# A change to a kernel

A Trainium2 kernel in raw Bass. Each change is traced through the code before it is run; then its result is given, and at the end why.

## The inputs

From the reference program:

~~~python
D_MODEL = 1024
BATCH = 1
SEQ = 256
DEPTH = 2
HEAD_DIM = 64
SB_HEADS = 8
FOX_HEADS = 8
DSA_HEADS = 8
DSA_KV_HEADS = 2
DSA_GROUP = DSA_HEADS // DSA_KV_HEADS
IDX_HEADS = 4
IDX_DIM = 64
BRANCH_WIDTH = SB_HEADS * HEAD_DIM
N_BRANCH = 3
D_FF = 4 * D_MODEL
ROPE_THETA = 500000.0
ROT_DIM = HEAD_DIM // 4
Q_BLOCK = 128
TOPK_MAX = 256
NORM_EPS = 1e-6
COL_SIZES = (
    SB_HEADS * HEAD_DIM, SB_HEADS * HEAD_DIM, SB_HEADS * HEAD_DIM,
    FOX_HEADS * HEAD_DIM, FOX_HEADS * HEAD_DIM, FOX_HEADS * HEAD_DIM,
    FOX_HEADS,
    DSA_HEADS * HEAD_DIM, DSA_KV_HEADS * HEAD_DIM, DSA_KV_HEADS * HEAD_DIM,
    IDX_HEADS * IDX_DIM, IDX_DIM, IDX_HEADS,
    N_BRANCH * D_MODEL,
)
COL_TOTAL = sum(COL_SIZES)
COL_SPLITS = tuple(sum(COL_SIZES[:i + 1]) for i in range(len(COL_SIZES) - 1))
N_MIXERS = 2
N_EVEN = (DEPTH + 1) // 2
N_ODD = DEPTH // 2
ALPHA = (2.0 * DEPTH) ** 0.25
BETA_INIT = (8.0 * DEPTH) ** -0.25
LN_EPS = 1e-5
GDN_K_HEADS = 4
GDN_V_HEADS = 8
def setup_inputs(seed=0):
    out = dict(first_inputs(seed))
    for name, value in second_inputs(seed + 1).items():
        if name != "x":
            out[name + "_2"] = value
    return out
def setup_inputs(seed=0):
    import zlib
    import numpy as np
    out = dict(_drawn_inputs(seed))
    spreads = {}
    factors = {'a_norm_w_2': 8.0, 'b_b_in_2': 4.734, 'b_sinks_2': 8.0, 'rel_bias_2': 2.714}
    for name, (base, spread) in spreads.items():
        noise = np.random.default_rng([zlib.crc32(name.encode()), seed]).standard_normal(out[name].shape)
        drawn = base * np.exp(spread * noise) if base else spread * noise
        out[name] = jnp.asarray(drawn.astype(out[name].dtype))
    for name, factor in factors.items():
        out[name] = (out[name] * factor).astype(out[name].dtype)
    return out
~~~

## The kernel

This version passes the check below. Parts that the changes do not touch are left out, as marked.

~~~python
from contextlib import ExitStack, contextmanager
import numpy as np
# ... lines 3 to 8 stand in the diff
ACT = mybir.ActivationFunctionType
AX_X = mybir.AxisListType.X
P = 128
T = 256
NT = T // P
D = 1024
KC = D // P
DEPTH = 2
HD = 64
# ... lines 18 to 23 stand in the diff
TAKEN = -3.4e38
# ... lines 25 to 27 left out
C_COLS = 1100
D_FF = 4096
RMS_EPS, LN_EPS, GDN_EPS = 1e-6, 1e-5, 1e-6
ALPHA = (2.0 * DEPTH) ** 0.25
# ... lines 32 to 34 left out
SWA_HEADS, SWA_WINDOW = 16, 128
BUCKETS, MAX_DIST = 32, 128
FFN_DIM, EXPERT_DIM, E = 2816, 3584, 8
FB = 256
# ... lines 39 to 42 left out
def constants():
# ... lines 44 to 66 left out
    at, cols = {}, 0
    for name, a in parts.items():
        at[name] = (cols, a.shape[1])
        cols += a.shape[1]
    return np.concatenate([np.asarray(a, np.float32) for a in parts.values()], 1).copy(), at
CONSTS, CONST_AT = constants()
# ... lines 73 to 87 stand in the diff
        return s
    @contextmanager
    def semaphores(self):
        outer, self.sems = (self.scope, self.sems), []
        with ExitStack() as self.scope:
            yield self.sems
        self.scope, self.sems = outer
    def const(self, name):
        a, n = CONST_AT[name]
        return self.consts[:, a:a + n]
    def level(self, k):
        a = CONST_AT["level"][0] + k * P
# ... lines 100 to 106 stand in the diff
        if len(shape) == 3:
            v = v.rearrange("p (a b c) -> p a b c", a=shape[0], b=shape[1])
        return v, at + n
class Weights:
    def __init__(self, core, tag, slots, plan):
        self.core, self.slots, self.plan = core, slots, plan
        self.landed = [core.sem(f"{tag}_landed{i}") for i in range(slots)]
        self.tile_used = core.sem(f"{tag}_tile_used")
    def tile(self, n, chunks, cols):
        return self.core.ring[:, n % self.slots, 0:chunks * cols].rearrange("p (c n) -> p c n", c=chunks)
    def load(self, sp, n):
        chunks, parts = self.plan[n]
        cols = sum(a.shape[2] for a in parts)
        at = 0
        for i, a in enumerate(parts):
# ... lines 122 to 124 left out
            dma.then_inc(self.landed[n % self.slots], 16)
    def fill(self, sp):
        for n in range(min(self.slots, len(self.plan))):
            self.load(sp, n)
    def refill(self, sp, first, last):
        for n in range(first, last):
            if n + self.slots < len(self.plan):
                sp.wait_ge(self.tile_used, n + 1)
                self.load(sp, n + self.slots)
    def wait(self, pe, n):
        before = sum(len(self.plan[i][1]) for i in range(n % self.slots, n + 1, self.slots))
        pe.wait_ge(self.landed[n % self.slots], 16 * before)
# ... lines 137 to 143 left out
        def _(sp):
            for s in sems:
                sp.sem_clear(s)
def row_broadcast(a):
    return a.rearrange("(o n) -> o n", o=1).broadcast_to([P, a.shape[0]])
def norm_stage(core, tag, gain, shift, eps, out=None, add=None, before=None):
    nc = core.nc
    y, at = core.part(0, NT, D)
    g, at = core.part(at, D)
    b, at = core.part(at, D)
    stats, at = core.part(at, NT, 12)
    mv, at = core.part(at, NT, 2)
    rstd, at = core.part(at, NT, 1)
# ... lines 157 to 232 left out
def pair(core, n):
    return core.banks[2 * (n % 2)], core.banks[2 * (n % 2) + 1]
def projection_stage(core, tag, w, jobs, lhs=None, setup=None):
# ... lines 236 to 238 left out
    first, last = jobs[0][0], jobs[-1][0] + 1
    with nc.Block() as block:
        @block.sync
        def _(sp):
            w.refill(sp, first, last)
# ... lines 244 to 268 left out
        def _(act):
            for n, (tile, form, cols, store) in enumerate(jobs):
                act.wait_ge(w.tile_used, tile + 1)
                store(act, 0, pair(core, n)[0]).then_inc(act_stored, 1)
        @block.vector
        def _(dve):
            for n, (tile, form, cols, store) in enumerate(jobs):
                dve.wait_ge(w.tile_used, tile + 1)
                store(dve, 1, pair(core, n)[1]).then_inc(dve_stored, 1)
def copy(eng, core, out, in_):
    return eng.copy(out, in_) if eng is core.nc.scalar else eng.tensor_copy(out, in_)
# ... lines 280 to 283 left out
def keep_T(core, dst, factor=None):
# ... lines 285 to 289 left out
def keep_N(core, dst):
    def store(eng, half, bank):
        out = dst[:, half, :]
        return copy(eng, core, out, bank[:, 0:out.shape[1]])
    return store
def turn_stage(core, tag, src, dst, chunks, column=None):
# ... lines 296 to 300 left out
    steps = [(n, range(2 * n, min(2 * n + 2, chunks))) for n in range(-(-chunks // 2))]
# ... lines 302 to 318 left out
        def _(act):
            for n, cs in steps[0::2]:
                store(act, n, cs).then_inc(act_stored, 1)
        @block.vector
        def _(dve):
            for n, cs in steps[1::2]:
                store(dve, n, cs).then_inc(dve_stored, 1)
def softmax_stage(core, tag, at, heads, q, k, v, mask, out, bias=None, sink=None):
    nc = core.nc
    z, at = core.part(at, 2, TRI)
    p, at = core.part(at, 2, TRI)
    pT, at = core.part(at, 2, TRI)
    top, at = core.part(at, heads, NT)
    minus, at = core.part(at, heads, NT)
    total, at = core.part(at, heads, NT)
    extra, at = core.part(at, heads, NT)
# ... lines 335 to 428 left out
    z, at = core.part(at, 2, TRI)
    small, at = core.part(at, 2, TRI)
    sp_, at = core.part(at, 2, TRI)
    w, at = core.part(at, 2, TRI)
# ... lines 433 to 539 left out
        def _(sp):
            sp.dma_start(b, row_broadcast(b_forget)).then_inc(s["loaded"], 16)
# ... lines 542 to 548 left out
            dve.scalar_tensor_tensor(out=e, in0=u, scalar=-1.0, in1=u, op0=ALU.mult, op1=ALU.min).then_inc(s["step"], 1)
            dve.wait_ge(s["step"], 2)
            dve.tensor_scalar(u, u, -1.0, 0.0, ALU.mult, ALU.max).then_inc(s["step"], 1)
# ... lines 552 to 557 left out
        def _(act):
            act.wait_ge(s["step"], 2)
            act.activation(e, e, ACT.Exp).then_inc(s["exp"], 1)
            act.wait_ge(s["exp"], 1)
            act.activation(e, e, ACT.Ln, bias=1.0).then_inc(s["log"], 1)
# ... lines 563 to 579 left out
        def _(sp):
            sp.dma_start(pos, positions.rearrange("o (t p) -> p (o t)", p=P), allow_slow_non_contiguous=True)\
              .then_inc(s["loaded"], 16)
# ... lines 583 to 603 left out
        def _(act):
            act.wait_ge(s["done"], 1)
            act.activation(sin, sin, ACT.Sin)
            act.activation(cos, cos, ACT.Sin)
# ... lines 608 to 610 left out
    half = ROT // 2
# ... lines 612 to 634 left out
        def _(act):
            act.wait_ge(s["rotated"], 2 * NT)
            for t in range(NT):
                act.mul(flat[:, t, 0:512], proj[:, t, 8:520], HD ** -0.5)
                act.copy(flat[:, t, 768:1024], proj[:, t, 776:1032])
# ... lines 640 to 650 left out
    relu, at = core.part(at, 2, TRI)
    score, at = core.part(at, TRI)
    best, at = core.part(at, NT, 8)
    w, at = core.part(at, NT, 4)
# ... lines 655 to 702 left out
            dve.tensor_tensor(mask, mask, core.const("neg"), ALU.add)
# ... lines 704 to 714 left out
    sig, at = core.part(at, 4, BANK)
    prod, at = core.part(at, 4, BANK)
# ... lines 717 to 720 left out
        def _(sp):
            w.refill(sp, first, first + 3 * NB)
# ... lines 723 to 780 left out
def output_stage(core, tag, w, first, yT, alpha=None):
    nc = core.nc
    added = core.sem(f"{tag}_added")
    with nc.Block() as block:
        @block.sync
        def _(sp):
            w.refill(sp, first, first + 2)
        @block.tensor
        def _(pe):
            for half in range(2):
                w.wait(pe, first + half)
                wt = w.tile(first + half, KC, BW)
# ... lines 793 to 796 left out
                mm.then_inc(w.tile_used, 1)
        @block.vector
        def _(dve):
            for half in range(2):
                dve.wait_ge(w.tile_used, first + half + 1)
                for t in range(NT):
                    xs = core.x[:, t, half * BANK:(half + 1) * BANK]
                    add_to_x(dve, xs, core.banks[2 * half + t][:], alpha)
def add_to_x(dve, xs, more, alpha):
# ... lines 806 to 929 stand in the diff
    cols = [(n, n + BW) for n in range(0, 6 * BW, BW)]
    cols += [(6 * BW + j * BW, 6 * BW + min(C_COLS, (j + 1) * BW)) for j in range(3)]
    plan = [(KC, [w_in[:, :, s:e]]) for s, e in cols]
    g = 6 * BW + C_COLS
    for b in range(3):
        for half in range(2):
# ... lines 936 to 948 left out
        def _(sp):
            sp.dma_start(core.consts[:], a["consts"]).then_inc(loaded, 16)
            sp.dma_start(core.x[:], a["x"].rearrange("o (t p) d -> p (o t) d", p=P)).then_inc(loaded, 16)
            sp.wait_ge(loaded, 32)
# ... lines 953 to 956 left out
        def _(sp):
            sp.dma_start(out.rearrange("o (t p) d -> p (o t) d", p=P), core.x[:]).then_inc(stored, 16)
            sp.wait_ge(stored, 16)
def build(nc, a, out, until=9, part=None):
# ... lines 961 to 993 stand in the diff
            v = v.rearrange("p (a b c) -> p a b c", a=shape[0], b=shape[1])
        return v
# ... lines 996 to 1002 stand in the diff
                     + [(4 + h, "N", BW, keep_N(core, z[:, :, h * BW:(h + 1) * BW])) for h in range(2)]
                     + [(6, "N", 16, keep_N(core, ba))])
# ... lines 1005 to 1022 left out
    o, end2 = core.part(end2, NT, D)
    assert raw_end <= 16 * (PAD + T)
# ... lines 1025 to 1031 stand in the diff
    gdn_scan_stage(core, S, qkT, kv, kbg, kdec, qd, kb[:, 0:8, :], kb[:, 8:16, :], TT[:, 0:8, :], TT[:, 8:16, :], o)
    gdn_out_stage(core, a, o, z, sqo=AT.rearrange("p a b -> p (a b)"), st=core.part(end2, 16)[0],
                  nw=core.part(end2 + 16, P)[0])
    turn_stage(core, "gdn_turn", o, core.xT, KC, lambda t, c: o[:, t, c::KC])
    output_stage(core, "gdn_out", w, 7, core.xT, ALPHA)
def conv_stage(core, a, raw, conv, wload, wconv, z, ba):
    nc = core.nc
    s = {n: core.sem(f"conv_{n}") for n in ("loaded", "turned", "taps", "padded", "tap", "silu")}
    with nc.Block() as block:
        @block.sync
        def _(sp):
            sp.dma_start(wload[0:CONV * 16, :], a["a_conv_w_2"][0].rearrange("j (c p) -> (j c) p", p=P))\
              .then_inc(s["loaded"], 16)
        @block.tensor
        def _(pe):
            pe.wait_ge(s["loaded"], 16)
            pe.transpose(core.banks[0][:, 0:CONV * 16], wload[0:CONV * 16, :], core.const("ident")[0:64, 0:64])\
              .then_inc(s["turned"], 1)
        @block.vector
        def _(dve):
            dve.memset(raw[:, :, 0:PAD], 0.0).then_inc(s["padded"], 1)
# ... lines 1053 to 1082 left out
        def _(pool):
            for c in range(8):
                pool.tensor_tensor(sq[:, c, :], conv[:, c, :], conv[:, c, :], ALU.mult).then_inc(s["squares"], 1)
# ... lines 1086 to 1117 left out
        def _(sp):
            sp.dma_start(g["alog"], row_broadcast(a["a_a_log_2"][0])).then_inc(s["loaded"], 16)
            sp.dma_start(g["dt"], row_broadcast(a["a_dt_bias_2"][0])).then_inc(s["loaded"], 16)
# ... lines 1121 to 1149 left out
            then(dve.tensor_copy(g["last"], core.banks[0][:, 16:24]))
# ... lines 1151 to 1315 left out
                dve.tensor_tensor(S[:, grp[n], :], core.const("ident").rearrange("p (o m) -> p o m", o=1)
                                  .broadcast_to([P, 4, P]), B[:, n, :, :], ALU.subtract).then_inc(s["S0"], 1)
# ... lines 1318 to 1385 left out
def gdn_out_stage(core, a, o, z, sqo, st, nw):
# ... lines 1387 to 1391 left out
    with nc.Block() as block:
        @block.sync
        def _(sp):
            sp.dma_start(nw, row_broadcast(a["a_norm_w_2"][0])).then_inc(s["loaded"], 16)
        @block.gpsimd
        def _(pool):
            pool.wait_ge(s["loaded"], 16)
            for t in range(NT):
                pool.wait_ge(s["square"], t + 1)
                v = z[:, t, :].rearrange("p (h d) -> p h d", d=P)
                pool.tensor_tensor(v, v, nwb, ALU.mult).then_inc(s["gated"], 1)
        @block.scalar
        def _(act):
            for t in range(NT):
                act.activation(sqo[:, t * D:(t + 1) * D], o[:, t, :], ACT.Square).then_inc(s["square"], 1)
# ... lines 1407 to 1409 left out
        def _(dve):
            for t in range(NT):
                dve.wait_ge(s["square"], t + 1)
# ... lines 1413 to 1418 left out
            for t in range(NT):
                v = oh[:, 8 * t:8 * t + 8, :]
                dve.tensor_tensor(v, v, st[:, 8 * t:8 * t + 8].rearrange("p (h o) -> p h o", o=1)
                                  .broadcast_to([P, 8, P]), ALU.mult).then_inc(s["step"], 1)
            for t in range(NT):
# ... lines 1424 to 1482 stand in the diff
    scratch = nc.dram_tensor("band_rows", [P, SWA_HEADS, TRI], F32).ap()
    b = a["b_b_in_2"][0]
    q_dim = SWA_HEADS * HD
    with nc.Block() as block:
# ... lines 1487 to 1506 left out
        def _(pe):
            pe.wait_ge(s["loaded"], 16)
            pe.matmul(core.banks[0][0:SWA_HEADS, 0:TRI], rel[0:BUCKETS, :], core.const("bucket")[0:BUCKETS, :],
                      start=True, stop=True).then_inc(s["row"], 1)
        @block.vector
        def _(dve):
            dve.wait_ge(s["row"], 1)
            dve.tensor_tensor(rows_[0:SWA_HEADS, :], core.banks[0][0:SWA_HEADS, 0:TRI],
                              core.const("window")[0:SWA_HEADS, :], ALU.add).then_inc(s["windowed"], 1)
            dve.wait_ge(s["biases"], 16 * 5)
            dve.tensor_scalar(bq, bq, HD ** -0.5, None, ALU.mult)
def swa_stages(core, a, w, first):
    qT, at = core.part(0, 8, T)
    kT, at = core.part(at, 2, T)
# ... lines 1521 to 1529 stand in the diff
        def store(eng, half, bank):
# ... lines 1531 to 1560 left out
        def _(sp):
            sp.dma_start(r["w"], rows(a["moe_router_2"][0], KC)).then_inc(s["loaded"], 16)
            fill(sp)
# ... lines 1564 to 1608 left out
                    then(dve.tensor_scalar(r["part"][:, t, i, :], oh[:, t, i, :], weight[:, t:t + 1], None, ALU.mult))
# ... lines 1610 to 1622 left out
                then(dve.tensor_scalar(r["more"], r["busiest"], float(n * CAP), None, ALU.is_gt))
                then(dve.tensor_tensor(r["count"], r["count"], r["more"], ALU.add))
            then(dve.tensor_copy(r["rounds"], r["count"]))
            then(dve.tensor_copy(r["load"], core.banks[1][:, 2 * E:3 * E]))
            then(dve.tensor_scalar(r["loadf"], r["load"], float(SMALL_CAP), None, ALU.is_gt))
            then(dve.tensor_copy(r["large"], r["loadf"]))
def moe_plan(a, e, following):
    def plan(e):
        g, u = rows(a["moe_w_gate_2"][0, e], KC), rows(a["moe_w_up_2"][0, e], KC)
        d = a["moe_w_down_2"][0, e]
# ... lines 1633 to 1639 stand in the diff
                          ALU.is_equal).then_inc(s["picked"], 1)
# ... lines 1641 to 1647 left out
        mm = pe.transpose(core.banks[6][0:CAP, t * P:(t + 1) * P], r["weigh"][:, t, :], core.const("ident"))
# ... lines 1649 to 1656 left out
def expert_stage(core, w, e, following, large, r, acc):
    nc = core.nc
    steps = EXPERT_DIM // FB
    n_tiles = 2 * steps
    xe, yT, ye, sg, hT = r["xe"], r["yT"], r["ye"], r["sg"], r["hT"]
    s = r["sems"]
    TURN_BACK, SPREAD, TURN_NEXT, GATHER = 1, (3, 5), 7, 9
    def up(i):
        return 0 if i == 0 else 2 * i - 1
    def down(i):
        return 2 * i + 2 if i < steps - 1 else 2 * steps - 1
    with nc.Block() as block:
        @block.sync
        def _(sp):
            w.refill(sp, 0, n_tiles)
# ... lines 1672 to 1762 left out
        def _(pe):
            with pe.If(large == 0):
                pe_program(pe, SMALL_CAP)
            with pe.Else():
                pe_program(pe, CAP)
# ... lines 1768 to 1780 left out
    n_tiles = 2 * (EXPERT_DIM // FB)
# ... lines 1782 to 1793 left out
        def _(pe):
            turn_weights(pe, core, r, s)
            pe.wait_ge(s["weighT"], 1)
            gather(pe, core, r, s)
        @block.vector
        def _(dve):
            choose(dve, r, 0, s)
            dve.wait_ge(s["gathered"], 1)
            dve.tensor_copy(r["xe"][:, 4:8, :].rearrange("p a b -> p (a b)"), core.banks[7][:])
# ... lines 1803 to 1809 left out
        def _(pool):
            pool.memset(r["weighT_before"], 0.0)
            pool.memset(r["yT"], 0.0)
    tidy(core, s.values())
def round_end_stage(core, r, acc):
    s = r["sems"]
    with core.nc.Block() as block:
# ... lines 1817 to 1829 left out
        def _(act):
            act.wait_ge(s["turned_back"], 1)
            act.copy(r["ye"][:, 0:BANK], core.banks[6][:]).then_inc(s["ye"], 1)
# ... lines 1833 to 1842 left out
        def _(pool):
            pool.tensor_scalar(r["rank"], r["rank"], float(-CAP), None, ALU.add)
            pool.tensor_scalar(r["load"], r["load"], float(-CAP), None, ALU.add).then_inc(s["picked"], 1)
            pool.wait_ge(s["picked"], 1)
            pool.tensor_scalar(r["loadf"], r["load"], float(SMALL_CAP), None, ALU.is_gt).then_inc(s["picked"], 1)
# ... lines 1848 to 1850 left out
def moe_stages(core, a):
    nc = core.nc
    at = 0
    r = {"slot": core.const("slot")}
    acc, at = core.part(at, NT, D)
    for name, shape in (("w", (KC, E)), ("logits", (NT, E)), ("top", (NT, 8)), ("index", (NT, 8)), ("indexf", (NT, 8)),
# ... lines 1857 to 1860 left out
                        ("xe", (KC, CAP)), ("yT", (KC, CAP)), ("ye", (D,)), ("sg", (2, 2 * CAP)), ("hT", (2, 2, CAP))):
# ... lines 1862 to 1868 stand in the diff
    rounds = nc.values_load(r["rounds"][0:1, 0:1], min_val=1, max_val=ROUNDS,
                            skip_runtime_bounds_check_because="a sum of ROUNDS comparisons, the first always true")
    with nc.Fori(0, rounds):
        round_start_stage(core, r)
        with nc.Fori(0, E) as e:
            following = (e + 1) % E
# ... lines 1875 to 1879 left out
        round_end_stage(core, r, acc)
# ... lines 1881 to 1887 stand in the diff
            dve.tensor_copy(core.x[:, 0, :], acc[:, 0, :])
        @block.scalar
        def _(act):
# ... lines 1891 to 1902 stand in the diff
                            lambda n: (2, [rows_by_chunk(d[n * FB:(n + 1) * FB, :])]))
        swa_first = len(mid.plan)
# ... lines 1905 to 1910 left out
        ln_g, ln_b = a["ln_g_2"], a["ln_b_2"]
        with core.nc.Block() as block:
# ... lines 1913 to 1933 stand in the diff
    nc = bacc.Bacc("TRN2", target_bir_lowering=False, num_devices=1)
    arrays, args = {}, {}
    for name, value in [*inputs.items(), ("consts", CONSTS)]:
        value = np.ascontiguousarray(value)
        arrays[f"in_{name}"] = value
        args[name] = nc.dram_tensor(f"in_{name}", value.shape, mybir.dt.from_np(value.dtype),
                                    kind="ExternalInput").ap()
# ... lines 1941 to 1944 left out
~~~

## The check

Each version is built for the chip and then run in the instruction-level simulator with its race detector on. The run must end, and the outputs must be finite and agree with the reference within bounds. A version can fail by a data race, a semaphore race, a deadlock, NaN or inf, wrong values, a read of memory that it has not written, or a refusal by the build. The simulator fills memory that was never written with NaN and refuses most reads of bytes that still belong to an earlier tile. The race detector takes semaphore waits and drains, with what follows from them, as order. Queue order serves between TensorE's matmuls and transposes, except in the row-tile case below; on another engine it does not order a compute instruction's write after an earlier compute instruction's read, whatever the distance. It also counts as data races, when nothing orders them, two engines on one PSUM bank and 32-partition quadrant, reads included; two matmuls from different row tiles of one tiling mode into one bank and quadrant; and two Pool instructions in which different Q7 cores both read or both write the same 16 partitions, the cores being counted from each operand's start partition. A wait on an engine's compute instruction covers its earlier compute instructions. Most reads of SBUF or PSUM bytes last written under another tensor's name are refused, padding included.

## Change 1, to the kernel above

~~~diff
--- before.py
+++ after.py
@@ -3,6 +3,7 @@
 import concourse.bass as bass
 from concourse import mybir
 F32 = mybir.dt.float32
+F32R = mybir.dt.float32r
 I32 = mybir.dt.int32
 U32 = mybir.dt.uint32
 ALU = mybir.AluOpType
@@ -18,6 +19,8 @@
 BW = 512
 BANK = 512
 SLOT = KC * BW
+SLOTS = 6
+ARENA = 15232
 TRI = 3 * P
 NEG = -1.0e30
 MASKED = -3.0e38
@@ -73,15 +76,19 @@
 class Core:
     def __init__(self, nc, ctx):
         self.nc, self.ctx = nc, ctx
-        self.ring = self.sbuf("ring", [P, 7, SLOT])
+        self.ring = self.sbuf("ring", [P, SLOTS, SLOT])
         self.consts = self.sbuf("consts", [P, CONSTS.shape[1]])
         self.x = self.sbuf("x", [P, NT, D])
         self.xT = self.sbuf("xT", [P, KC, T])
-        self.arena = self.sbuf("arena", [P, 15232])
         self.banks = [ctx.enter_context(nc.psum_tensor(f"bank{i}", [P, BANK], F32)) for i in range(8)]
         self.scope, self.sems = ctx, []
     def sbuf(self, name, shape, dt=F32):
         return self.ctx.enter_context(self.nc.sbuf_tensor(name, shape, dt))[:]
+    @contextmanager
+    def scratch(self, name):
+        with self.nc.sbuf_tensor(f"{name}_arena", [P, ARENA], F32) as arena:
+            self.arena = arena[:]
+            yield
     def sem(self, name):
         s = self.scope.enter_context(self.nc.semaphore(name))
         self.sems.append(s)
@@ -100,7 +107,7 @@
         return self.consts[:, a:a + P]
     def part(self, at, *shape):
         n = int(np.prod(shape))
-        assert at + n <= 15232, (at, n)
+        assert at + n <= ARENA, (at, n)
         v = self.arena[:, at:at + n]
         if len(shape) == 2:
             v = v.rearrange("p (a b) -> p a b", a=shape[0])
@@ -806,124 +813,208 @@
     if alpha is None:
         return dve.tensor_tensor(xs, more, xs, ALU.add)
     return dve.scalar_tensor_tensor(out=xs, in0=xs, scalar=alpha, in1=more, op0=ALU.mult, op1=ALU.add)
-def down_products(pe, core, h, wt, chunks, first, last):
-    for t in range(NT):
-        for half in range(2):
-            for c in range(chunks):
-                mm = pe.matmul(core.banks[4 + 2 * t + half][:], h[:, c, t * P:(t + 1) * P],
-                               wt[:, c, half * BANK:(half + 1) * BANK], start=(first and c == 0),
-                               stop=(last and c == chunks - 1))
-    return mm
-def relu2_stage(core, tag, w, first):
-    nc = core.nc
-    n_f = D_FF // BW
-    r, at = core.part(0, 2, SLOT // 4)
-    hT, at = core.part(at, 2, SLOT // 4)
-    h4 = [hT[:, i, :].rearrange("p (c t) -> p c t", t=T) for i in range(2)]
-    s = {n: core.sem(f"{tag}_{n}") for n in ("relu", "square", "down")}
-    def up(i):
-        return first + (0 if i == 0 else 2 * i - 1)
-    def down(i):
-        return first + (2 * i + 2 if i < n_f - 1 else 2 * n_f - 1)
-    with nc.Block() as block:
-        @block.sync
-        def _(sp):
-            w.refill(sp, first, first + 2 * n_f)
-        @block.tensor
-        def _(pe):
-            for i in range(n_f + 1):
-                if i < n_f:
-                    w.wait(pe, up(i))
-                    if i >= 2:
-                        pe.wait_ge(s["relu"], 2 * (i - 1))
-                    wt = w.tile(up(i), KC, BW)
-                    for half, bank in enumerate(pair(core, i)):
-                        for f in range(2 * half, 2 * half + 2):
-                            for c in range(KC):
-                                mm = pe.matmul(bank[:, (f % 2) * T:(f % 2 + 1) * T], wt[:, c, f * P:(f + 1) * P],
-                                               core.xT[:, c, :], start=(c == 0), stop=(c == KC - 1))
-                    mm.then_inc(w.tile_used, 1)
-                if i >= 1:
-                    w.wait(pe, down(i - 1))
-                    pe.wait_ge(s["square"], 2 * i)
-                    down_products(pe, core, h4[(i - 1) % 2], w.tile(down(i - 1), BW // P, D), BW // P,
-                                  i == 1, i == n_f).then_inc(w.tile_used, 1)
-        @block.scalar
-        def _(act):
-            for i in range(n_f):
-                act.wait_ge(w.tile_used, up(i) + 1 - first + first)
+def mlp_stage(core, tag, w, first, steps, gated, alpha=None):
+    nc = core.nc
+    chunks = 2 if gated else BW // P
+    n_tiles = 2 * steps
+    ups = [0] + [2 * i - 1 for i in range(1, steps)]
+    downs = [2 * i + 2 for i in range(steps - 1)] + [n_tiles - 1]
+    role = {n: ("up", i) for i, n in enumerate(ups)}
+    role.update({n: ("down", i) for i, n in enumerate(downs)})
+    n_units = 2 * n_tiles
+    yields = (1,) if gated else (0, 1)
+    names = ("x_high", "x_low", "weight_high", "weight_low", "unit_used", "active", "product", "hidden_high",
+             "hidden_low")
+    s = {n: core.sem(f"{tag}_{n}") for n in names}
+    def hidden_count(i, half):
+        return len(yields) * i + yields.index(half) + 1
+    with ExitStack() as memory:
+        def sbuf(name, shape, dt):
+            return memory.enter_context(nc.sbuf_tensor(f"{tag}_{name}", shape, dt))[:]
+        high, low = sbuf("high", [P, 2, SLOT // 2], F32R), sbuf("low", [P, 2, SLOT // 2], F32R)
+        xh, xl = sbuf("xh", [P, KC, T], F32R), sbuf("xl", [P, KC, T], F32R)
+        hh, hl = sbuf("hh", [P, 2, chunks, T], F32R), sbuf("hl", [P, 2, chunks, T], F32R)
+        hidden = sbuf("hidden", [P, 2, len(yields), BANK], F32)
+        def raw(u):
+            n, half = divmod(u, 2)
+            if role[n][0] == "up":
+                return w.tile(first + n, KC, BW)[:, :, half * 2 * P:(half + 1) * 2 * P]
+            return w.tile(first + n, chunks, D)[:, :, half * BANK:(half + 1) * BANK]
+        def unit(buffers, u):
+            _, k, cols = raw(u).shape
+            return buffers[:, u % 2, 0:k * cols].rearrange("p (k n) -> p k n", k=k)
+        def hidden_piece(i, half):
+            return hidden[:, i % 2, yields.index(half), :]
+        def split_piece(buffer, i, half):
+            c = 2 * yields.index(half)
+            return buffer[:, i % 2, c:c + 2, :].rearrange("p a b -> p (a b)")
+        def pending(u, behind):
+            v = u - behind
+            if 0 <= v < n_units and role[v // 2][0] == "up":
+                return role[v // 2][1], v % 2
+            return None
+        with nc.Block() as block:
+            @block.sync
+            def _(sp):
+                for n in range(n_tiles):
+                    sp.wait_ge(s["weight_low"], 2 * (n + 1))
+                    sp.sem_inc(w.tile_used, 1)
+                    if first + n + w.slots < len(w.plan):
+                        w.load(sp, first + n + w.slots)
+            @block.tensor
+            def _(pe):
+                def passes(u, stationary_is_weight):
+                    return ((unit(high, u), False), (unit(high, u), True), (unit(low, u), False))
+                for u in range(n_units):
+                    n, half = divmod(u, 2)
+                    kind, i = role[n]
+                    pe.wait_ge(s["weight_high"], u + 1)
+                    if kind == "up":
+                        bank = pair(core, i)[half]
+                        if i >= 2:
+                            if half in yields and gated:
+                                pe.wait_ge(s["product"], hidden_count(i - 2, half))
+                            else:
+                                pe.wait_ge(s["active"], i - 1 if gated else hidden_count(i - 2, half))
+                        for f in range(2):
+                            for j, (wt, x_low) in enumerate(passes(u, True)):
+                                if u == 0 and f == 0 and j < 2:
+                                    pe.wait_ge(s["x_low" if x_low else "x_high"], 2)
+                                if j == 2 and f == 0:
+                                    pe.wait_ge(s["weight_low"], u + 1)
+                                for c in range(KC):
+                                    mm = pe.matmul(bank[:, f * T:(f + 1) * T], wt[:, c, f * P:(f + 1) * P],
+                                                   (xl if x_low else xh)[:, c, :], start=(j == 0 and c == 0),
+                                                   stop=(j == 2 and c == KC - 1))
+                    else:
+                        pe.wait_ge(s["hidden_low"], hidden_count(i, yields[-1]))
+                        for t in range(NT):
+                            for j, (wt, h_low) in enumerate(passes(u, False)):
+                                if j == 2 and t == 0:
+                                    pe.wait_ge(s["weight_low"], u + 1)
+                                for c in range(chunks):
+                                    mm = pe.matmul(core.banks[4 + 2 * t + half][:],
+                                                   (hl if h_low else hh)[:, i % 2, c, t * P:(t + 1) * P], wt[:, c, :],
+                                                   start=(i == 0 and j == 0 and c == 0),
+                                                   stop=(i == steps - 1 and j == 2 and c == chunks - 1))
+                    mm.then_inc(s["unit_used"], 1)
+            @block.scalar
+            def _(act):
+                for u in range(n_units + 1):
+                    if u < n_units:
+                        if u % 2 == 0:
+                            w.wait(act, first + u // 2)
+                        if u >= 2:
+                            act.wait_ge(s["unit_used"], u - 1)
+                        act.copy(unit(high, u), raw(u)).then_inc(s["weight_high"], 1)
+                    if u == 0:
+                        for k in range(2):
+                            act.copy(xh[:, 4 * k:4 * k + 4, :], core.xT[:, 4 * k:4 * k + 4, :]).then_inc(s["x_high"], 1)
+                    step = pending(u, 2)
+                    if step is not None:
+                        i, half = step
+                        act.wait_ge(s["unit_used"], u - 1)
+                        if not gated or half == 0:
+                            if i >= 2:
+                                act.wait_ge(s["hidden_low"], hidden_count(i - 2, yields[-1] if gated else half))
+                            act.activation(hidden_piece(i, yields[0] if gated else half), pair(core, i)[half][:],
+                                           ACT.Silu if gated else ACT.Relu).then_inc(s["active"], 1)
+                    step = pending(u, 3)
+                    if step is not None and step[1] in yields:
+                        i, half = step
+                        act.wait_ge(s["product"], hidden_count(i, half))
+                        if i >= 2:
+                            act.wait_ge(s["unit_used"], 2 * (downs[i - 2] + 1))
+                        act.copy(split_piece(hh, i, half), hidden_piece(i, half)).then_inc(s["hidden_high"], 1)
+            @block.vector
+            def _(dve):
+                for u in range(n_units + 1):
+                    if u < n_units:
+                        dve.wait_ge(s["weight_high"], u + 1)
+                        dve.tensor_tensor(unit(low, u), raw(u), unit(high, u), ALU.subtract)\
+                           .then_inc(s["weight_low"], 1)
+                    if u == 0:
+                        for k in range(2):
+                            dve.wait_ge(s["x_high"], k + 1)
+                            c = slice(4 * k, 4 * k + 4)
+                            dve.tensor_tensor(xl[:, c, :], core.xT[:, c, :], xh[:, c, :], ALU.subtract)\
+                               .then_inc(s["x_low"], 1)
+                    step = pending(u, 2)
+                    if step is not None and step[1] in yields:
+                        i, half = step
+                        h = hidden_piece(i, half)
+                        if gated:
+                            dve.wait_ge(s["unit_used"], u - 1)
+                            dve.wait_ge(s["active"], i + 1)
+                            other = pair(core, i)[half][:]
+                        else:
+                            dve.wait_ge(s["active"], hidden_count(i, half))
+                            other = h
+                        dve.tensor_tensor(h, h, other, ALU.mult).then_inc(s["product"], 1)
+                    step = pending(u, 3)
+                    if step is not None and step[1] in yields:
+                        i, half = step
+                        dve.wait_ge(s["hidden_high"], hidden_count(i, half))
+                        dve.tensor_tensor(split_piece(hl, i, half), hidden_piece(i, half), split_piece(hh, i, half),
+                                          ALU.subtract).then_inc(s["hidden_low"], 1)
                 for half in range(2):
-                    if i >= 2:
-                        act.wait_ge(s["square"], 2 * (i - 2) + half + 1)
-                    act.activation(r[:, i % 2, half * BANK:(half + 1) * BANK], pair(core, i)[half][:], ACT.Relu)\
-                       .then_inc(s["relu"], 1)
-        @block.vector
-        def _(dve):
-            for i in range(n_f):
-                for half in range(2):
-                    dve.wait_ge(s["relu"], 2 * i + half + 1)
-                    if i >= 2:
-                        dve.wait_ge(w.tile_used, down(i - 2) + 1)
-                    v = r[:, i % 2, half * BANK:(half + 1) * BANK]
-                    dve.tensor_tensor(hT[:, i % 2, half * BANK:(half + 1) * BANK], v, v, ALU.mult)\
-                       .then_inc(s["square"], 1)
-            dve.wait_ge(w.tile_used, down(n_f - 1) + 1)
-            for t in range(NT):
-                for half in range(2):
-                    xs = core.x[:, t, half * BANK:(half + 1) * BANK]
-                    add_to_x(dve, xs, core.banks[4 + 2 * t + half][:], None)
+                    dve.wait_ge(s["unit_used"], n_units - 1 + half)
+                    for t in range(NT):
+                        xs = core.x[:, t, half * BANK:(half + 1) * BANK]
+                        add_to_x(dve, xs, core.banks[4 + 2 * t + half][:], alpha)
 def mlp_plan(steps, up, down):
     plan = [up(0)]
     for i in range(1, steps):
         plan += [up(i), down(i - 1)]
     return plan + [down(steps - 1)]
 def layer(core, a, w, i):
-    nc = core.nc
-    norm_stage(core, "mix_norm", a["g_mix"][i], None, RMS_EPS, before=w.fill)
-    brT = [None] * 3
-    at = 0
-    for b in range(3):
-        brT[b], at = core.part(at, BW // P, T)
-    br, at = core.part(at, NT, BW)
-    qT, at = core.part(at, 4, T)
-    kT, at = core.part(at, 4, T)
-    v, at = core.part(at, NT, BW)
-    projection_stage(core, "a_proj", w, [(0, "T", BW, keep_T(core, qT, HD ** -0.5)), (1, "T", BW, keep_T(core, kT)),
-                                         (2, "N", BW, keep_N(core, v))])
-    stick_stage(core, "stick", at, qT, kT, v, br)
-    turn_stage(core, "a_turn", br, brT[0], BW // P)
-    def c_cols(j):
-        return core.cproj[:, :, j * BW:min(C_COLS, (j + 1) * BW)]
-    projection_stage(core, "bc_proj", w, [(3, "T", BW, keep_T(core, qT, HD ** -0.5)), (4, "T", BW, keep_T(core, kT)),
-                                          (5, "N", BW, keep_N(core, v))]
-                     + [(6 + j, "N", c_cols(j).shape[2], keep_N(core, c_cols(j))) for j in range(3)])
-    cum, at2 = core.part(at, T)
-    tmp, at2 = core.part(at2, 40)
-    decay_stage(core, "decay", core.cproj[:, :, 0:8], a["b_forget"][i], cum, tmp)
-    def head_rows(x, chunk=lambda h: h // 2):
-        return lambda h: x[HD * (h % 2):HD * (h % 2) + HD, chunk(h), :]
-    softmax_stage(core, "forget", at2, 8, head_rows(qT), head_rows(kT),
-                  lambda h, j: v[:, j, h * HD:(h + 1) * HD], lambda h, t: core.const("neg")[:, P * t:P + 2 * P * t], br,
-                  bias=(lambda h: core.const("ident")[0:8, h:h + 1].broadcast_to([8, P]), cum[0:8, :]))
-    turn_stage(core, "b_turn", br, brT[1], BW // P)
-    at = 3 * (BW // P) * T + NT * BW
-    flat, end = core.part(at, NT, 9 * P)
-    tmp, end = core.part(end, 320)
-    rope_stage(core, "rope", core.cproj, flat, core.cos, core.sin, tmp)
-    cT, end = core.part(end, 9, T)
-    turn_stage(core, "c_fold", flat, cT, 9)
-    mask, free = core.part(at, TRI)
-    indexer_stage(core, "index", free, cT, core.cproj[:, :, 1096:1100], mask)
-    softmax_stage(core, "sparse", end, 8, head_rows(cT), head_rows(cT, lambda h: 4 + h // 4),
-                  lambda h, j: core.cproj[:, j, 648 + HD * (h // 4):648 + HD * (h // 4) + HD],
-                  lambda h, t: mask[:, P * t:P + 2 * P * t], br)
-    turn_stage(core, "c_turn", br, brT[2], BW // P)
-    y, at = core.part(3 * (BW // P) * T, NT, D)
-    gate_stage(core, "gate", at, w, 9, brT, y)
-    turn_stage(core, "y_turn", y, core.xT, KC, lambda t, c: y[:, t, c::KC])
-    output_stage(core, "mix_out", w, 18, core.xT)
-    norm_stage(core, "mlp_norm", a["g_mlp"][i], None, RMS_EPS)
-    relu2_stage(core, "mlp", w, 20)
+    with core.scratch("mixer"), core.nc.sbuf_tensor("cproj", [P, NT, C_COLS], F32) as cproj:
+        core.cproj = cproj[:]
+        norm_stage(core, "mix_norm", a["g_mix"][i], None, RMS_EPS, before=w.fill)
+        brT = [None] * 3
+        at = 0
+        for b in range(3):
+            brT[b], at = core.part(at, BW // P, T)
+        br, at = core.part(at, NT, BW)
+        qT, at = core.part(at, 4, T)
+        kT, at = core.part(at, 4, T)
+        v, at = core.part(at, NT, BW)
+        projection_stage(core, "a_proj", w, [(0, "T", BW, keep_T(core, qT, HD ** -0.5)), (1, "T", BW, keep_T(core, kT)),
+                                             (2, "N", BW, keep_N(core, v))])
+        stick_stage(core, "stick", at, qT, kT, v, br)
+        turn_stage(core, "a_turn", br, brT[0], BW // P)
+        def c_cols(j):
+            return core.cproj[:, :, j * BW:min(C_COLS, (j + 1) * BW)]
+        projection_stage(core, "bc_proj", w, [(3, "T", BW, keep_T(core, qT, HD ** -0.5)), (4, "T", BW, keep_T(core, kT)),
+                                              (5, "N", BW, keep_N(core, v))]
+                         + [(6 + j, "N", c_cols(j).shape[2], keep_N(core, c_cols(j))) for j in range(3)])
+        cum, at2 = core.part(at, T)
+        tmp, at2 = core.part(at2, 40)
+        decay_stage(core, "decay", core.cproj[:, :, 0:8], a["b_forget"][i], cum, tmp)
+        def head_rows(x, chunk=lambda h: h // 2):
+            return lambda h: x[HD * (h % 2):HD * (h % 2) + HD, chunk(h), :]
+        softmax_stage(core, "forget", at2, 8, head_rows(qT), head_rows(kT),
+                      lambda h, j: v[:, j, h * HD:(h + 1) * HD], lambda h, t: core.const("neg")[:, P * t:P + 2 * P * t], br,
+                      bias=(lambda h: core.const("ident")[0:8, h:h + 1].broadcast_to([8, P]), cum[0:8, :]))
+        turn_stage(core, "b_turn", br, brT[1], BW // P)
+        at = 3 * (BW // P) * T + NT * BW
+        flat, end = core.part(at, NT, 9 * P)
+        tmp, end = core.part(end, 320)
+        rope_stage(core, "rope", core.cproj, flat, core.cos, core.sin, tmp)
+        cT, end = core.part(end, 9, T)
+        turn_stage(core, "c_fold", flat, cT, 9)
+        mask, free = core.part(at, TRI)
+        indexer_stage(core, "index", free, cT, core.cproj[:, :, 1096:1100], mask)
+        softmax_stage(core, "sparse", end, 8, head_rows(cT), head_rows(cT, lambda h: 4 + h // 4),
+                      lambda h, j: core.cproj[:, j, 648 + HD * (h // 4):648 + HD * (h // 4) + HD],
+                      lambda h, t: mask[:, P * t:P + 2 * P * t], br)
+        turn_stage(core, "c_turn", br, brT[2], BW // P)
+        y, at = core.part(3 * (BW // P) * T, NT, D)
+        gate_stage(core, "gate", at, w, 9, brT, y)
+        turn_stage(core, "y_turn", y, core.xT, KC, lambda t, c: y[:, t, c::KC])
+        output_stage(core, "mix_out", w, 18, core.xT)
+        norm_stage(core, "mlp_norm", a["g_mlp"][i], None, RMS_EPS)
+    mlp_stage(core, "mlp", w, 20, D_FF // BW, gated=False)
     tidy(core, core.sems)
 def layer_plan(a, i):
     w_in = rows(a["w_in"][i], KC)
@@ -961,33 +1052,35 @@
     ctx = ExitStack()
     with ctx:
         core = Core(nc, ctx)
-        core.cproj = core.sbuf("cproj", [P, NT, C_COLS])
         core.cos = core.sbuf("cos", [P, NT, ROT // 2])
         core.sin = core.sbuf("sin", [P, NT, ROT // 2])
         start_stage(core, a)
-        tmp, _ = core.part(0, 36)
-        angles_stage(core, a["positions"], core.cos, core.sin, tmp)
+        with core.scratch("start"):
+            tmp, _ = core.part(0, 36)
+            angles_stage(core, a["positions"], core.cos, core.sin, tmp)
         if until != 2:
             with core.semaphores():
                 first = Weights(core, "layer", 6, None)
                 with nc.Fori(0, DEPTH) as i:
                     first.plan = layer_plan(a, i)
                     layer(core, a, first, i)
-            norm_stage(core, "final", a["g_final"], None, RMS_EPS, out=core.x)
+            with core.scratch("final"):
+                norm_stage(core, "final", a["g_final"], None, RMS_EPS, out=core.x)
         else:
             turn_stage(core, "dbg", core.x, core.xT, KC, lambda t, c: core.x[:, t, c::KC])
         if until > 1:
             second_block(core, a, part)
         end_stage(core, out)
-def gdn_stages(core, a, w):
-    nc = core.nc
-    free = core.ring[:, 2:7, :].rearrange("p a b -> p (a b)")
-    at = [0]
-    def extra(*shape):
+def gdn_stages(core, a, w, more):
+    nc = core.nc
+    free = {"slot0": core.ring[:, 0, :], "slots3-5": core.ring[:, 3:SLOTS, :].rearrange("p a b -> p (a b)"),
+            "more": more}
+    at = {name: 0 for name in free}
+    def extra(*shape, where="slots3-5"):
         n = int(np.prod(shape))
-        v = free[:, at[0]:at[0] + n]
-        at[0] += n
-        assert at[0] <= 5 * SLOT
+        assert at[where] + n <= free[where].shape[1]
+        v = free[where][:, at[where]:at[where] + n]
+        at[where] += n
         if len(shape) == 2:
             v = v.rearrange("p (a b) -> p a b", a=shape[0])
         if len(shape) == 3:
@@ -996,7 +1089,7 @@
     raw, end = core.part(0, 16, PAD + T)
     z, end = core.part(end, NT, D)
     ba, end = core.part(end, NT, 16)
-    conv = extra(16, T)
+    conv = extra(16, T, where="slot0")
     def keep_raw(c0):
         return keep_T(core, raw[:, c0:c0 + 4, PAD:PAD + T])
     projection_stage(core, "gdn_proj", w, [(c, "T", BW, keep_raw(4 * c)) for c in range(4)]
@@ -1025,7 +1118,7 @@
     beta = ba[:, :, 0:8]
     gdn_decay_stage(core, a, ba, beta, g, kv, kbg, kdec)
     AT, S, TT, qkT, kb = extra(16, P), extra(16, P), extra(16, P), extra(16, P), extra(16, P)
-    W, B, DT = extra(4, 4, P), extra(4, 4, P), extra(4, 4, P)
+    W, B, DT = extra(4, 4, P), extra(4, 4, P, where="more"), extra(4, 4, P, where="more")
     gdn_scores_stage(core, conv, beta, g, kb, qd, DT, AT, qkT)
     gdn_inverse_stage(core, AT, S, TT, W, B)
     vn, vn1 = kb, W.rearrange("p a b c -> p (a b) c")
@@ -1424,59 +1517,6 @@
                 dve.wait_ge(s["step"], t + 1)
                 dve.wait_ge(s["gated"], t + 1)
                 dve.tensor_tensor(o[:, t, :], o[:, t, :], z[:, t, :], ALU.mult)
-def swiglu_stage(core, tag, w, first, steps):
-    nc = core.nc
-    sg, at = core.part(0, 2, BW)
-    hT, at = core.part(at, 2, BW)
-    s = {n: core.sem(f"{tag}_{n}") for n in ("silu", "hidden")}
-    def up(i):
-        return first + (0 if i == 0 else 2 * i - 1)
-    def down(i):
-        return first + (2 * i + 2 if i < steps - 1 else 2 * steps - 1)
-    with nc.Block() as block:
-        @block.sync
-        def _(sp):
-            w.refill(sp, first, first + 2 * steps)
-        @block.tensor
-        def _(pe):
-            for i in range(steps + 1):
-                if i < steps:
-                    w.wait(pe, up(i))
-                    if i >= 2:
-                        pe.wait_ge(s["hidden"], i - 1)
-                    wt = w.tile(up(i), KC, 2 * FB)
-                    for half, bank in enumerate(pair(core, i)):
-                        for f in range(2):
-                            for c in range(KC):
-                                mm = pe.matmul(bank[:, f * T:(f + 1) * T], wt[:, c, (2 * half + f) * P:(2 * half + f + 1) * P],
-                                               core.xT[:, c, :], start=(c == 0), stop=(c == KC - 1))
-                    mm.then_inc(w.tile_used, 1)
-                if i >= 1:
-                    w.wait(pe, down(i - 1))
-                    pe.wait_ge(s["hidden"], i)
-                    h = hT[:, (i - 1) % 2, :].rearrange("p (c t) -> p c t", t=T)
-                    down_products(pe, core, h, w.tile(down(i - 1), 2, D), 2, i == 1, i == steps)\
-                        .then_inc(w.tile_used, 1)
-        @block.scalar
-        def _(act):
-            for i in range(steps):
-                act.wait_ge(w.tile_used, up(i) + 1)
-                if i >= 2:
-                    act.wait_ge(s["hidden"], i - 1)
-                act.activation(sg[:, i % 2, :], pair(core, i)[0][:], ACT.Silu).then_inc(s["silu"], 1)
-        @block.vector
-        def _(dve):
-            for i in range(steps):
-                dve.wait_ge(s["silu"], i + 1)
-                if i >= 2:
-                    dve.wait_ge(w.tile_used, down(i - 2) + 1)
-                dve.tensor_tensor(hT[:, i % 2, :], sg[:, i % 2, :], pair(core, i)[1][:], ALU.mult)\
-                   .then_inc(s["hidden"], 1)
-            dve.wait_ge(w.tile_used, down(steps - 1) + 1)
-            for t in range(NT):
-                for half in range(2):
-                    xs = core.x[:, t, half * BANK:(half + 1) * BANK]
-                    add_to_x(dve, xs, core.banks[4 + 2 * t + half][:], ALPHA)
 def swa_bias_stage(core, a, rows_, bias, rel, bq, bk, bv, sink):
     nc = core.nc
     s = {n: core.sem(f"band_{n}") for n in ("loaded", "row", "windowed", "stored", "biases", "done", "scaled")}
@@ -1521,9 +1561,9 @@
     v, at = core.part(at, NT, P)
     bias, at = core.part(at, SWA_HEADS, T)
     out, at = core.part(at, NT, D)
+    small, at = core.part(at, 160)
     rows_, _ = core.part(at, TRI)
     rel, end = core.part(at + TRI, SWA_HEADS)
-    small = core.cproj[:, 0, :]
     bq, bk, bv, sink = small[:, 0:8], small[:, 8:10], small[:, 16:144], small[:, 144:160]
     swa_bias_stage(core, a, rows_, bias, rel, bq, bk, bv, sink)
     def with_bias(dst, cols, c0, factor):
@@ -1633,7 +1673,7 @@
         return mlp_plan(EXPERT_DIM // FB,
                         lambda n: (KC, [g[:, :, n * FB:(n + 1) * FB], u[:, :, n * FB:(n + 1) * FB]]),
                         lambda n: (2, [rows_by_chunk(d[n * FB:(n + 1) * FB, :])]))
-    return plan(e) + plan(following)[0:7]
+    return plan(e) + plan(following)[0:SLOTS]
 def choose(dve, r, e, s):
     for t in range(NT):
         dve.tensor_scalar(r["pick"][:, t, :], r["slot"], r["rank"][:, t, bass.ds(e, 1)], None,
@@ -1862,7 +1902,7 @@
         r[name], at = core.part(at, *shape)
     r["index"], r["rounds"] = r["index"].bitcast(U32), r["rounds"].bitcast(I32)
     r["large"] = r["large"].bitcast(I32)
-    w = Weights(core, "moe", 7, moe_plan(a, 0, 0))
+    w = Weights(core, "moe", SLOTS, moe_plan(a, 0, 0))
     router_stage(core, a, r, acc, w.fill)
     s = r["sems"] = {n: core.sem(f"moe_{n}") for n in ("picked", "weighed", "gathered", "weigh_turned", "weighT", "silu",
                                                        "hidden", "turned_back", "ye", "spread", "added")}
@@ -1881,7 +1921,7 @@
     with nc.Block() as block:
         @block.sync
         def _(sp):
-            for n in range(7):
+            for n in range(w.slots):
                 sp.wait_ge(w.landed[n], 16 * len(w.plan[n][1]))
         @block.vector
         def _(dve):
@@ -1891,12 +1931,12 @@
             act.copy(core.x[:, 1, :], acc[:, 1, :])
 def second_block(core, a, part=None):
     with core.semaphores():
-        gdn = Weights(core, "gdn", 7, None)
+        gdn = Weights(core, "gdn", SLOTS, None)
         w_in = rows(a["a_w_in_2"][0], KC)
         w_out = rows(a["a_w_out_2"][0], KC)
         edges = [(c, min(c + BW, 3088)) for c in range(0, 3088, BW)]
         gdn.plan = [(KC, [w_in[:, :, s:e]]) for s, e in edges] + [(KC, [w_out[:, :, h * BW:(h + 1) * BW]]) for h in range(2)]
-        mid = Weights(core, "mid", 7, None)
+        mid = Weights(core, "mid", SLOTS, None)
         g, u = rows(a["ffn_w_gate_2"][0], KC), rows(a["ffn_w_up_2"][0], KC)
         d = a["ffn_w_down_2"][0]
         mid.plan = mlp_plan(FFN_DIM // FB, lambda n: (KC, [g[:, :, n * FB:(n + 1) * FB], u[:, :, n * FB:(n + 1) * FB]]),
@@ -1913,21 +1953,24 @@
             @block.sync
             def _(sp):
                 gdn.fill(sp)
-        gdn_stages(core, a, gdn)
-        norm_stage(core, "ln00", ln_g[0, 0], ln_b[0, 0], LN_EPS, out=core.x, before=mid.fill)
+        with core.scratch("gdn"), core.nc.sbuf_tensor("gdn_more", [P, SLOT], F32) as more:
+            gdn_stages(core, a, gdn, more[:])
+            norm_stage(core, "ln00", ln_g[0, 0], ln_b[0, 0], LN_EPS, out=core.x, before=mid.fill)
         if part == "gdn":
             return
-        swiglu_stage(core, "ffn", mid, 0, FFN_DIM // FB)
-        norm_stage(core, "ln01", ln_g[0, 1], ln_b[0, 1], LN_EPS, out=core.x)
-        if part == "ffn":
-            return
-        swa_stages(core, a, mid, swa_first)
-        norm_stage(core, "ln10", ln_g[1, 0], ln_b[1, 0], LN_EPS, out=core.x)
+        mlp_stage(core, "ffn", mid, 0, FFN_DIM // FB, gated=True, alpha=ALPHA)
+        with core.scratch("swa"):
+            norm_stage(core, "ln01", ln_g[0, 1], ln_b[0, 1], LN_EPS, out=core.x)
+            if part == "ffn":
+                return
+            swa_stages(core, a, mid, swa_first)
+            norm_stage(core, "ln10", ln_g[1, 0], ln_b[1, 0], LN_EPS, out=core.x)
         if part == "swa":
             return
         tidy(core, core.sems)
-    moe_stages(core, a)
-    norm_stage(core, "ln11", ln_g[1, 1], ln_b[1, 1], LN_EPS, out=core.x)
+    with core.scratch("moe"):
+        moe_stages(core, a)
+        norm_stage(core, "ln11", ln_g[1, 1], ln_b[1, 1], LN_EPS, out=core.x)
 def kernel(**inputs):
     import concourse.bacc as bacc
     from concourse.bass_utils import run_bass_kernel_spmd
~~~

### Trace

1. Diff in order.
   - `F32R`, `SLOTS = 6` and `ARENA` are added. The ring goes from 7 slots to 6.
   - `arena` becomes a scoped tensor, one name per scope.
   - `relu2_stage` and `swiglu_stage` become `mlp_stage`: buffers high, low, xh, xl, hh, hl and hidden, nine semaphores, banks 0-7.
   - `layer` scopes `cproj`.
   - `gdn_stages` draws extras from slot 0, slots 3-5 and `more`.
   - swa `small` moves into the arena.
   - `moe_plan` appends `[0:SLOTS]`, the moe `Weights` takes `SLOTS`, and its final wait covers `w.slots`.
   - gdn and mid take 6 slots.

2. Space, per partition. Ring 98304, x 8192, xT 8192, cos and sin 128: 114816 B plus consts.
   - The mlp stage adds high/low 32768, xh/xl 16384, hh/hl 16384 and hidden 8192, which is 73728.
   - The gdn scope adds 60928 + 16384 = 77312, so 192128 plus consts.
   - The old total was 114688 + 16384 + 60928 + 8800 + 128 = 200928 plus consts, and it fitted. The new peak is smaller.

3. gdn ring. There are 7 input tiles and 2 output tiles. `refill(sp, 0, 7)` loads tile 6 into slot 0, tile 7 into slot 1 and tile 8 into slot 2.
   - `conv` takes 16*256 = 4096 elements of slot 0, written after the projection block has used tile 6.
   - Slots 3-5 hold 12288: AT, S, TT, qkT and kb are 10240, and W is 2048, so exactly full.
   - B and DT fill `more` with 4096. The old sum 20480 = 5*4096 shows that the omitted lines hold no further `extra`.

4. mlp shapes. An up unit is 8*256 = 2048. A down unit is 4*512 = 2048, or 2*512 = 1024 when gated. `split_piece` is 2*256 = 512, one bank. For gated, unit half 0 is gate and half 1 is up, matching `[g, u]` in the plan.

5. mlp order, D_FF: steps 8, 32 units. Tiles run up0, up1, down0, up2, down1 and so on.
   - u=0: ACT writes high[0], DVE writes low[0], and PE waits for `weight_high` 1, `x_high` 2, `x_low` 2 and `weight_low` 1.
   - u=4 (down0): PE waits `hidden_low` 2. ACT at iteration 4 waits `unit_used` 3, then does the Relu of unit 2 and the hh copy of unit 1. DVE follows with the product and then hl. All of this needs only units 0-2 finished, so there is no cycle.
   - u=30 (down7): it needs the hidden piece of unit 27, made at iteration 30 after `unit_used` 29. PE reaches 29 without unit 30.
   - Is low[u%2] overwritten early? DVE waits on `weight_high` u+1, which follows ACT's `unit_used` u-1. Closed by that chain.

6. Other mlp hazards.
   - An up bank is reused at i>=2 after `active` or `product` of step i-2.
   - hidden is reused after `hidden_low` of i-2, which follows `hidden_high`.
   - hh is reused after `unit_used` 2*(downs[i-2]+1), for i=2 the value 6.
   - Each start flag clears a whole bank's written bits (the Trainium skill's PSUM page). f=0 is complete before f=1 starts, and each down accumulation owns its bank.
   - Final adds read banks 4 and 6 at `unit_used` 31 while PE may still write 5 and 7.

7. Raw slot reuse. SP waits `weight_low` 2*(n+1) before loading tile n+6. Both readers are behind that count, since DVE waits on ACT's copy. `tile_used` is raised by SP once per tile, so the later waits on it in swa see the right base.

8. F32R operands. The split copies write F32R outputs and both matmul operands are F32R. The Trainium skill states no rule against reading them on VectorE. The omitted low*low product is negligible.

9. Scope crossings. `norm_stage` leaves its result in xT, and in x where `out=core.x` is passed; both are persistent. swa `small` is 160 wide, slices up to 144:160 fit, and the total to `rel` is 2048+512+256+4096+2048+160+384+16 = 9520 of 15232. Its contents are loaded in the bias stage.

10. moe ring. `EXPERT_DIM // FB` = 14, so an expert has 28 tiles. `w.refill(sp, 0, n_tiles)` loads n+6 for n=0..27, that is tiles 6..33. Tiles 28..33 are the next expert's tiles 0..5. Which slots do they take? `tile` and `load` use `n % self.slots`: 28%6=4, 29 gives 5, 30 gives 0, 31 gives 1, 32 gives 2, 33 gives 3. The next trip of `nc.Fori(0, E)` replays the same code, with tile 0 expected in slot 0. With seven slots, 28%7=0 and the hand-over lined up. With six it is shifted by four. `layer` is not exposed, since it calls `w.fill` afresh each trip.

11. Semaphore counts at the hand-over. Parts of tiles 0..5 are 2,2,1,2,1,2. `w.wait(pe, 0)` asks `landed[0]` >= 32. Slot 0 received tiles 0,6,12,18,24,30, and tile 30 is the next expert's tile 2, a down tile with one part, 16. The per-expert reset lies in omitted lines. If it takes away what the expert's own tiles 0..27 brought, `landed[0]` stands at 16. PE then waits for 32, no `tile_used` rises, and SP cannot refill slot 0: a standing wait. The other reset, removing the refills' counts, would leave 32 and let expert 1 multiply by a down tile as if it were tile 0, giving finite wrong values. Either way the kernel cannot be right.

12. The closing block of moe also asks `landed[n]` >= 16*len(plan[n][1]): 32 for slot 0, confirming that the state carried between experts is meant to equal a fresh fill of tiles 0..5 in slots 0..5.

13. Weighing. The new mlp, the gdn layout and the scopes hold up in the printed lines. The certain fault is 28 tiles over 6 slots, met at expert 1 of the first round. The semaphore count is tested before the data is consumed, and the natural reset leaves 16 against a wait for 32, so a hang is forecast ahead of wrong values. The omitted reset lines keep wrong values as the second candidate.

Verdict before the run: it deadlocks (chance of passing: 4 in 100).

### Result

The version deadlocked.

~~~text
DeadlockException: Deadlock detected!
simulate(): machine quiescent with 44 timeline(s) still parked — deadlock:
  core 0 I-10165: parked on SemWait { wait: SyncWait { sync_type: semaphore, id: 109, ant_name: Some("moe_landed0"), wait_mode: sem_ge_imm, wait_value: Some(32), wait_reg: None }, receive_overhead_ns: 29 }
  core 0 I-10986: parked on SemWait { wait: SyncWait { sync_type: semaphore, id: 110, ant_name: Some("moe_tile_used"), wait_mode: sem_ge_imm, wait_value: Some(1), wait_reg: None }, receive_overhead_ns: 8 }
[cut]
~~~

## Trying a fix

Steps 10 and 11 found it: `moe_landed0` parked at 32 is the wait for tile 0's two parts, and `moe_tile_used` parked at 1 follows from it. The repair must give `moe` a slot count that divides 28 and fits six slots: four.

~~~diff
--- before.py
+++ after.py
@@ -21,4 +21,5 @@
 SLOT = KC * BW
 SLOTS = 6
+MOE_SLOTS = 4
 ARENA = 15232
 TRI = 3 * P
@@ -1674,5 +1675,5 @@
                         lambda n: (KC, [g[:, :, n * FB:(n + 1) * FB], u[:, :, n * FB:(n + 1) * FB]]),
                         lambda n: (2, [rows_by_chunk(d[n * FB:(n + 1) * FB, :])]))
-    return plan(e) + plan(following)[0:SLOTS]
+    return plan(e) + plan(following)[0:MOE_SLOTS]
 def choose(dve, r, e, s):
     for t in range(NT):
@@ -1903,5 +1904,5 @@
     r["index"], r["rounds"] = r["index"].bitcast(U32), r["rounds"].bitcast(I32)
     r["large"] = r["large"].bitcast(I32)
-    w = Weights(core, "moe", SLOTS, moe_plan(a, 0, 0))
+    w = Weights(core, "moe", MOE_SLOTS, moe_plan(a, 0, 0))
     router_stage(core, a, r, acc, w.fill)
     s = r["sems"] = {n: core.sem(f"moe_{n}") for n in ("picked", "weighed", "gathered", "weigh_turned", "weighT", "silu",
~~~

Tiles 28..31 now land in slots 0..3, where the next expert expects tiles 0..3, with parts 2, 2, 1, 2. The plan has 32 tiles, the refill stays one ring ahead, and the closing waits follow `w.slots`. No memory is added. The risk lies in left-out reset lines that assume another count, though an index of slot 6 would already have failed the build, and in values of the new `mlp_stage` that the deadlock hid. Chance of passing: 84 in 100.

The patched version passed the check.

The pass confirms that four slots restore the hand-over between experts, and with it that the new `mlp_stage` values hold within the bounds; the patched version was not run on a chip. The patch cures the fault. It gives up two slots of prefetch in the moe, and slots 4 and 5 of the ring stay idle there. The try's "must give `moe` a slot count that divides 28 and fits six slots: four" is too narrow: 1 and 2 divide 28 and fit as well. Seven slots would also restore the hand-over, but a second ring of seven slots does not fit beside the shared ring during the moe: rings of 98304 and 114688 bytes with the arena's 60928 exceed the 224 KiB of a partition. The try also trusted the left-out reset lines; the pass shows that they serve with four slots.

## Why change 1 failed

The rule comes from the code. `tile`, `load` and `landed` all go by `n % self.slots`, the last refills of `expert_stage` carry the next expert's first tiles, and the next `Fori` trip starts again at tile 0. So the tiles per expert must be a multiple of the slot count; 28 % 7 = 0 protected the first kernel. On a chip, the code itself puts tile 0 in the wrong slot, so it hangs or multiplies by the wrong tile (not run).

The trace in hindsight. The trace's forecast was right. Step 10 decided it, and step 11 derived the standing wait.

Step 5 is false in one detail: "the hidden piece of unit 27, made at iteration 30 after `unit_used` 29". `hidden_piece` is written at iteration 29 after `unit_used` 28, and only the hh and hl splits come at iteration 30. The conclusion stands.

Step 11 rested on left-out reset lines. The parked wait supports its subtracting reading over the wrong-values one. The message names no expert, so step 13's "expert 1 of the first round" is likely. The designs that steps 2 to 9 weigh are supported in the simulator by the patched version, which keeps that code.

To carry over. When a ring's slot count changes, check every loop that prefetches the next trip's tiles and restarts its tile numbers at 0: the tiles per trip must be a multiple of the slots. Otherwise the slot is wrong, and where tiles differ in their number of parts its semaphore count can be wrong too.
